# A change to a kernel

A Trainium2 kernel in Tile. Each change is traced through the code before it is run; then its result is given, and at the end why.

## The inputs

From the reference program:

~~~python
D_MODEL = 1024
BATCH = 1
SEQ = 512
DEPTH = 2
A_HEADS = 4
A_HEAD_DIM = 256
A_WIDTH = A_HEADS * A_HEAD_DIM
A_CHUNK = 64
CONV_WIDTH = 4
B_GROUPS = 4
B_GROUP_DIM = 256
B_WIDTH = B_GROUPS * B_GROUP_DIM
POOL_WINDOWS = (2, 4, 8, 16)
C_HEADS = 16
C_HEAD_DIM = 64
C_WIDTH = C_HEADS * C_HEAD_DIM
KV_RANK = 256
IDX_HEADS = 4
IDX_DIM = 64
TOP_K_MAX = 256
Q_BLOCK = 128
NUM_BUCKETS = 32
MAX_DISTANCE = 128
EPS = 1e-6
N_EVEN = (DEPTH + 1) // 2
N_ODD = DEPTH // 2
EVEN_SPLITS = (A_WIDTH, A_WIDTH, A_WIDTH, A_WIDTH, A_WIDTH, 2 * A_HEADS, B_WIDTH, B_WIDTH)
EVEN_IN = sum(EVEN_SPLITS)
ODD_SPLITS = (C_WIDTH, KV_RANK, IDX_HEADS * IDX_DIM, IDX_DIM, IDX_HEADS, C_WIDTH)
ODD_IN = sum(ODD_SPLITS)
N_MIXERS = 2
N_HEADS = 16
HEAD_DIM = 64
ATTN_WIDTH = N_HEADS * HEAD_DIM
A_KV_HEADS = 2
A_WINDOW = 128
B_KV_HEADS = 2
CMP_BLOCK = 32
CMP_STRIDE = 16
CMP_HIDDEN = 256
SEL_BLOCK = 64
SEL_TOPK = 16
SEL_LOCAL = 2
B_WINDOW = 512
REL_BUCKETS = 32
REL_MAX_DIST = 1024
def setup_inputs(seed=0):
    out = dict(first_inputs(seed))
    for name, value in second_inputs(seed + 1).items():
        if name != "x":
            out[name + "_2"] = value
    return out
def setup_inputs(seed=0):
    import zlib
    import numpy as np
    out = dict(_drawn_inputs(seed))
    spreads = {}
    factors = {'e_g_head': 5.278,
     'e_s_pool': 6.232,
     'o_norm': 4.941,
     'o_g_kv': 8.0,
     'o_g_q': 8.0,
     'o_g_k': 8.0,
     'attn_norm_2': 6.037,
     'a_b_qkv_2': 24.584,
     'a_sinks_2': 64.0,
     'a_b_o_2': 22.432,
     'b_cmp_pos_2': 200.0,
     'rel_table_2': 4.307,
     'ffn_norm_2': 8.0,
     'ffn_w_gu_2': 3.24,
     'ffn_w_down_2': 3.22,
     'b_w_in_2': 8.0,
     'b_cmp_w1_2': 8.0,
     'b_cmp_w2_2': 8.0,
     'b_w_o_2': 8.0}
    for name, (base, spread) in spreads.items():
        noise = np.random.default_rng([zlib.crc32(name.encode()), seed]).standard_normal(out[name].shape)
        drawn = base * np.exp(spread * noise) if base else spread * noise
        out[name] = jnp.asarray(drawn.astype(out[name].dtype))
    for name, factor in factors.items():
        out[name] = (out[name] * factor).astype(out[name].dtype)
    return out
~~~

## The kernel

This version passes the check below. Parts that the changes do not touch are left out, as marked.

~~~python
from contextlib import ExitStack
from itertools import chain
import numpy as np
import concourse.bass as bass
import concourse.tile as tile
from concourse import mybir
from concourse._compat import with_exitstack
F32 = mybir.dt.float32
F32R = mybir.dt.float32r
BF16 = mybir.dt.bfloat16
AF = mybir.ActivationFunctionType
ALU = mybir.AluOpType
AX = mybir.AxisListType.X
P = 128
# ... lines 15 to 21 left out
def f32(ap):
    return ap.bitcast(F32)
@with_exitstack
def kernel_body(ctx: ExitStack, tc: tile.TileContext, a: dict, out: bass.AP, upto: int = 9, start: int = 1):
# ... lines 26 to 30 left out
    wg = ctx.enter_context(tc.tile_pool(name="wg", bufs=1))
# ... lines 32 to 34 left out
    nar = ctx.enter_context(tc.tile_pool(name="nar", bufs=4))
# ... lines 36 to 44 left out
    def V(name, i=0, n=1, rows=slice(None)):
        o = VEC[name][0] + i
        return vec[rows, o:o + n]
    def C(name, i=0, n=None, rows=slice(None)):
        o, w = CST[name]
        return cst[rows, o + i:o + (w if n is None else i + n)]
# ... lines 51 to 63 left out
    banks = ctx.enter_context(tc.tile_pool(name="banks", bufs=1, space=bass.MemoryType.PSUM))
# ... lines 65 to 68 left out
        return banks.tile([P, T], F32, tag=f"b{i}", name=name)
    def set_banks(**roles):
# ... lines 71 to 73 left out
        psum["dense"] = psum["mm"]
    def use_mm(*roles):
        psum["mm"] = psum["dense"] + [i for r in roles for i in psum[r]]
    def ps_mm(name):
        return bank(min(psum["mm"], key=used.index), name)
    def ps_at(name, role="at"):
# ... lines 80 to 91 left out
        raw, = wtile("raw", 1024, F32, ("raw",))
# ... lines 93 to 111 left out
        pe.matmul(ps, wh, xh, start=first, stop=False)
        pe.matmul(ps, wh, xl, start=False, stop=False)
        pe.matmul(ps, wl, xh, start=False, stop=last)
    def dense(src, xh, xl, name="mm", M=P, w=None, mid=None, among=()):
# ... lines 116 to 129 left out
        with tc.issue_after(mid().ins) if mid else ExitStack():
# ... lines 131 to 181 left out
    def open_layer(name, raw, hl, tmps, roles, tw=T, weng=None):
        wpool["l"] = weng or [dve]
        es = ExitStack()
        set_banks(**roles)
        if raw or hl:
            wpool["ext"] = es.enter_context(tc.tile_pool(name=name + "w", bufs=1))
        wpool["raw"], wpool["hl"], wpool["nraw"], wpool["nhl"] = raw, hl, -1, -1
        lp = es.enter_context(tc.tile_pool(name=name, bufs=1))
        tp = es.enter_context(tc.tile_pool(name=name + "t", bufs=tmps))
        def tmp(nm, w=T):
            return tp.tile([P, tw], F32, tag="t", name=nm)[:, :w]
        return es, lp, tmp
# ... lines 194 to 209 left out
    def norm_split(n, k, gname, goff=0):
# ... lines 211 to 214 left out
        dve.scalar_tensor_tensor(l, X[k], g, f32(h), op0=ALU.mult, op1=ALU.subtract)
# ... lines 216 to 224 left out
    def rsqrt_cols(ps, scale, eps, n):
        v = nar.tile([P, 16], F32, tag="rv", name="rv")
        dve.tensor_scalar(v[:, :n], ps, scale, eps, op0=ALU.mult, op1=ALU.add)
# ... lines 228 to 243 left out
    def norm_bcast(n):
        pb, last = bcast_cols(lambda b: n.rtm[:, b:b + 1].to_broadcast([P, P]), "nrb")
# ... lines 246 to 256 left out
    def even():
        es, lp, tmp = open_layer("l1", 1, 3, 13, dict(mm=4, at=4), T + 16)
# ... lines 259 to 273 left out
        def proj(m, M=P, name="pj", mid=None, among=()):
            return dense(a["w_even"][m - 1], n.xh, n.xl, name, M, mid=mid, among=among)
        hg = lp.tile([P, 8], F32, name="hg")
        dve.tensor_scalar(hg, V("e_g_head", 0, 8), 0.5, None, op0=ALU.mult)
        hs = lp.tile([P, 8], F32, name="hs")
        dve.tensor_scalar(hs, V("e_s_pool", 0, 8), 0.5, None, op0=ALU.mult)
# ... lines 280 to 287 left out
        use_mm("at")
        gi, gf, ls, gF, gg, gM = (tmp("g4")[0:4] for j in range(6))
        ones4 = C("ones", 0, 1, rows=slice(0, 4)).to_broadcast([4, T])
        sc = dram.tile([4, T], F32, name="mscr")
        gcol = lp.tile([P, 32], F32, name="gcol")
        def gates(gt):
            for g, bias, o in ((gi, "b_i", 0), (gf, "b_f", 4)):
# ... lines 295 to 297 left out
                dve.tensor_scalar(g, ps[:4], V(bias, rows=slice(0, 4)), None, op0=ALU.add)
# ... lines 299 to 302 left out
            dve.tensor_tensor_scan(gF, ones4, ls, 0.0, op0=ALU.mult, op1=ALU.add)
            dve.tensor_sub(gg, gi, gF)
            dve.tensor_tensor_scan(gM, ones4, gg, 0.0, op0=ALU.mult, op1=ALU.max)
# ... lines 306 to 314 left out
        def conv_silu(ps, m, h, l):
# ... lines 316 to 320 left out
            for j in range(1, 4):
                dve.scalar_tensor_tensor(c, pre[:, 1 + j:1 + j + T], V("conv", j * 16 + m), c,
                                         op0=ALU.mult, op1=ALU.add)
            th = tmp("th")
            act.activation(th, c, AF.Tanh, scale=0.5)
            dve.scalar_tensor_tensor(th, th, 1.0, c, op0=ALU.add, op1=ALU.mult)
            split(h, l, th)
        def silu2(ps):
# ... lines 329 to 333 left out
            dve.scalar_tensor_tensor(s, th, 1.0, z, op0=ALU.add, op1=ALU.mult)
# ... lines 335 to 346 left out
        def v_tile_gates():
# ... lines 348 to 364 left out
            for b in range(NB):
                r = n.rtm[:, b:b + 1]
                dve.tensor_scalar(gt[:, b], pv[b][:, 256:], r, None, op0=ALU.mult)
# ... lines 368 to 390 left out
        def scores(h, r):
# ... lines 392 to 395 left out
            W = []
            for b in range(NB):
# ... lines 398 to 407 left out
                dve.scalar_tensor_tensor(wf, ps, 1.0 / 64, D, op0=ALU.mult, op1=ALU.mult)
                wh = lp.tile([P, w], F32R, tag=f"wh{b}", name="wh")
# ... lines 410 to 417 left out
        def values(h, r, W, so):
            vh, vl = r["v"]
            A = []
            ss = tmp("ss")
            for i in range(2):
                ps = ps_at("num")
                for b in range(NB):
                    vs = slice(i * P, (i + 1) * P)
                    mm3(ps[:, b * P:], vh[:, b, vs], vl[:, b, vs], *W[b], b == 0, b == NB - 1)
                av = tmp("av")
                dve.scalar_tensor_tensor(av, so[i], 1.0, ps, op0=ALU.add, op1=ALU.mult)
                A.append(av)
                if i == 0:
                    act.activation(ss, av, AF.Square)
                else:
                    s2 = tmp("cv")
                    act.activation(s2, av, AF.Square)
                    dve.tensor_add(ss, ss, s2)
            pq = ps_at("nq")
            among = []
            for x, of in enumerate((r["sum"], ss)):
                for b in range(NB):
                    among.append(lambda b=b, x=x, of=of: pe.matmul(
                        pq[:, 8 * x + 2 * b:8 * x + 2 * b + 2], of[:, b * P:(b + 1) * P], ones2, start=True, stop=True))
            pool_in(h, 0, [lambda: None] * 4 + among)
            nq = nar.tile([P, 16], F32, tag="nq", name="nq", bufs=2)
            dve.tensor_copy(nq, pq[:, :16])
            d = nar.tile([P, 4], F32, tag="den", name="den")
            dve.scalar_tensor_tensor(d, nq[:, 0:8:2], -1.0, nq[:, 0:8:2], op0=ALU.mult, op1=ALU.max)
            dve.tensor_max(d, d, gcol[:, 16 + h:32:4])
            dve.tensor_mul(d, d, d)
            dve.tensor_scalar(d, d, 4 * EPS, None, op0=ALU.mult)
            v = nar.tile([P, 4], F32, tag="hv", name="hv")
            dve.scalar_tensor_tensor(v, nq[:, 8:16:2], 1.0 / 256, d, op0=ALU.mult, op1=ALU.add)
            R = nar.tile([P, 4], F32, tag="hr", name="hr")
            pool.tensor_tensor(R, v, mhalf[:, :4], op=ALU.pow)
            pb = bcast_cols(lambda b: R[:, b:b + 1].to_broadcast([P, P]), "hrb")[0]
            RBh = tmp("RBh")
            act.copy(RBh, pb)
            return A, RBh
# ... lines 458 to 461 left out
        def finish_a(h, A, RBh, sz):
            for i in range(2):
                m = 2 * h + i
                dve.scalar_tensor_tensor(A[i], A[i], hg[:, m:m + 1], RBh, op0=ALU.mult, op1=ALU.mult)
# ... lines 466 to 470 left out
        def pool_in(g, i, among=()):
# ... lines 472 to 486 left out
            dve.scalar_tensor_tensor(q, cur[:, 16:], 1.0 / win, u[:, 16:], op0=ALU.mult, op1=ALU.subtract)
# ... lines 488 to 495 left out
        def pool_out(g, i):
# ... lines 497 to 504 left out
            dve.scalar_tensor_tensor(t, ps, hs[:, m:m + 1], s, op0=ALU.mult, op1=ALU.mult)
# ... lines 506 to 538 left out
        for h in range(4):
            more = h < 3
            W = scores(h, R[h])
# ... lines 542 to 547 left out
            A, RBh = values(h, R[h], W, so)
# ... lines 549 to 567 left out
            wo += wout(h)
        run_steps(wo, [a["w_odd"][m] for m in (4, 2)])
        es.close()
        return nx
    rsc = []
    ahead = const.tile([16, P], F32, name="ahead")
    pool.memset(ahead, -NEG)
    tab = const.tile([32, 2, 16], F32, name="tab")
    nc.scalar.dma_start(tab, a["tables"])
    def bias_rows(tmp, after=None):
        with tc.issue_after(after.ins) if after is not None else ExitStack():
            write_bias(tmp)
    def write_bias(tmp):
        for i in range(2):
            oh = tmp("oh")[:32]
            nc.scalar.dma_start(oh, a["onehot"][:, i])
            ps = ps_at("rb")
            pe.matmul(ps[:16], tab[:, i], oh, start=True, stop=True)
            rv = tmp("rv")[:16]
            act.activation(rv, ps[:16], AF.Identity, scale=-1.0)
            sc = dram.tile([P, 16, 640], F32, name=f"rsc{i}")
            sv = sc.rearrange("p h z -> h p z")
            nc.scalar.dma_start(sv[:, :, :T], rv[:, None, :].to_broadcast([16, P, T]))
            nc.scalar.dma_start(sv[:, :, T:], ahead[:, None, :].to_broadcast([16, P, P]))
            rsc.append(sc)
    def strip_ap(i, h, nh, x0, w):
        s = rsc[i]
        return bass.AP(tensor=s.tensor, offset=s.offset + 127 + x0 + h * 640,
                       ap=[[16 * 640 - 1, P], [640, nh], [1, w]])
    def attend(half, lp, qk, strip, probs, mask=None, gate=None, lbufs=2):
        i0 = 2 * half
        W0, nb = (i0 + 1) * P, i0 + 2
        W = 2 * W0 + P
        LL = lp.tile([P, W], F32, tag=f"L{half}", name="L", bufs=lbufs)
        sm = nar.tile([P, 8], F32, tag="sm", name="sm", bufs=8)
        Ls, lgs = [], []
        for ii in range(2):
            i, S = i0 + ii, W0 + ii * P
            if ii == 0 or half:
                bank = ps_at("lg", "lg")
            lg = bank[:, 0:S] if half or not ii else bank[:, P:P + S]
            masked = mask is not None and mask[i] is not None
            qk(lg, i, S, not masked)
            if masked:
                pe.matmul(lg, identb, mask[i], start=False, stop=True)
            lgs.append(lg)
        for ii, lg in enumerate(lgs):
            L = LL[:, ii * W0:ii * W0 + lg.shape[1]]
            dve.tensor_tensor_reduce(L, lg, strip[:, (1 - ii) * P:], 1.0, -NEG, op0=ALU.add, op1=ALU.min,
                                     accum_out=sm[:, ii:ii + 1])
            act.activation(L, L, AF.Exp, scale=-1.0, bias=sm[:, ii:ii + 1], accum_out=sm[:, 2 + ii:3 + ii])
# ... lines 619 to 625 stand in the diff
                (dve if ii == half else pool).tensor_scalar(Ls[ii], Ls[ii], sm[:, 4 + ii:5 + ii], gate(i0 + ii),
                                                            op0=ALU.mult, op1=ALU.mult)
        yield
        ph, pl = probs()
        order = [(b, ii) for b in range(nb) for ii in range(2) if ii or b < nb - 1]
        for o in range(0, len(order), 4):
            pt = ps_at("pt")
            blocks = order[o:o + 4]
            for x, (b, ii) in enumerate(blocks):
                pe.transpose(pt[:, x * P:(x + 1) * P], Ls[ii][:, b * P:(b + 1) * P], ident)
            w = len(blocks) * P
            d = slice(o * P, o * P + w)
            act.copy(ph[:, d], pt[:, :w])
            dve.tensor_sub(pl[:, d], pt[:, :w], f32(ph[:, d]))
        yield
    def prob_tiles(lp, half, heads, bufs):
        W = 3 * P if half == 0 else 7 * P
        return [lp.tile([P, heads, W], F32R, tag=f"p{x}{half}", name="p" + x, bufs=bufs) for x in "hl"]
    def attend_values(dst, half, vv, probs, start, stop):
        nb = 2 * half + 2
        for b in range(nb):
            w = P if b == nb - 1 else 256
            for x, p in enumerate(probs):
                pe.matmul(dst[:, :, 256 - w:], vv(b), p[:, :, 256 * b:256 * b + w], start=start and x + b == 0,
                          stop=stop and x == 1 and b == nb - 1)
    def qk2r(qd, k, half):
        def f(lg, i, S, stop):
            o = (i - 2 * half) * P
            pe.matmul(lg, qd[:, 0, o:o + P], k[:, :S], start=True, stop=False)
            pe.matmul(lg, qd[:, 1, o:o + P], k[:, :S], start=False, stop=stop)
        return f
    def qk2(q, k):
        def f(lg, i, S, stop):
            bs = slice(i * P, (i + 1) * P)
            pe.matmul(lg, q[:, bs], k[0][:, :S], start=True, stop=False)
            pe.matmul(lg, q[:, bs], k[1][:, :S], start=False, stop=stop)
        return f
    def stack_heads(qs, t, eng):
        for r in range(2):
            hi, lo = slice(64 * r, 64 * r + 64), slice(64 - 64 * r, 128 - 64 * r)
            act.copy(qs[r][hi], t[hi])
            eng.tensor_sub(qs[r][lo], t[hi], f32(qs[r][hi]))
    def gather_pair(p, o, half, tmp):
        t = tmp("ol")
        act.copy(t[0:64], p[64:128])
        for r in range(2):
            c = slice(256 * r, 256 * r + 256)
            dve.tensor_add(o[64 * r:64 * r + 64, 256 * half:256 * half + 256], p[0:64, c], t[0:64, c])
    def odd(n):
        es, lp, tmp = open_layer("l2", 0, 0, 5, dict(mm=2, at=2, lg=2, po=2), weng=[pool])
        use_mm("lg", "po")
        def rt(name):
            return (lp.tile([P, T], F32R, tag="rh", name=name + "h", bufs=9),
                    lp.tile([P, T], F32R, tag="rl", name=name + "l", bufs=9))
        def evac(ps):
            t = tmp("ev")
            dve.tensor_mul(t, ps, n.RB)
            return t
        def proj(m, done):
            def run(w):
                ps = ps_mm("pj")
                for k, _ in enumerate(parts(ps, w, n.xh, n.xl)):
                    if k < KD - 1:
                        yield
                done(ps)
                yield
            return (lambda: wload(a["w_odd"][m], 1024)), run
        gqk = lp.tile([P, 1], F32, name="gqk")
        dve.scalar_tensor_tensor(gqk, V("o_g_q"), -0.125, V("o_g_k"), op0=ALU.mult, op1=ALU.mult)
        zero = C("zero").to_broadcast([P, T])
        Z = {}
        def index_keys(pk):
            ki = Z["ki"] = rt("ki")
            kf = tmp("kf")
            dve.tensor_mul(kf[0:64], pk[0:64], n.RB[0:64])
            dve.tensor_mul(kf[64:128], pk[0:64], n.RB[0:64])
            split(ki[0], ki[1], kf)
            wt = Z["wt"] = tmp("wt")
            dve.tensor_mul(wt[0:4], pk[64:68], n.RB[64:68])
        wi = lp.tile([P, 16], F32, name="wi")
        def index_weights():
            pw = ps_at("wi")
            for b in range(NB):
                pe.transpose(pw[:, 4 * b:4 * b + 4], Z["wt"][0:4, b * P:(b + 1) * P], ident[:4, :4])
            dve.tensor_scalar(wi, pw[:, :16], 1.0 / 16, None, op0=ALU.mult)
        qi = []
        def index_query(ps):
            t = evac(ps)
            r = rt("qi")
            stack_heads(r, t, (dve, dve)[len(qi) // 2])
            qi.extend(r)
        def score_tiles():
            l0 = lp.tile([P, 384], F32, tag="L0", name="s0", bufs=2)
            l1 = lp.tile([P, 896], F32, tag="L1", name="s1", bufs=2)
            return {1: l0[:, :256], 2: l1[:, 512:], 3: l1[:, :512]}
        bufA, bufB = score_tiles(), score_tiles()
        def score(i, h):
            S = (i + 1) * P
            sc = bufA[i]
            ps = ps_at("is")[:, :S]
            for x in range(2):
                pe.matmul(ps, qi[h][:, i * P:S], Z["ki"][x][:, :S], start=x == 0, stop=x == 1)
            r = tmp("rl", S)
            act.activation(r, ps, AF.Relu)
            dve.scalar_tensor_tensor(sc, r, wi[:, 4 * i + h:4 * i + h + 1], sc if h else zero[:, :S],
                                     op0=ALU.mult, op1=ALU.add)
# ... lines 732 to 735 left out
        def topk(*blocks):
# ... lines 737 to 739 left out
                    src, dst = cur[i]
                    m8 = nar.tile([P, 8], F32, tag="m8", name="m8")
                    dve.max(m8, src)
                    dve.match_replace(dst, m8, src, SENT)
                    cur[i] = dst, src
                yield
            for i in blocks:
                masks[i] = lp.tile([P, (i + 1) * P], BF16, name=f"mask{i}")
                dve.tensor_scalar(masks[i], cur[i][0], -2e38, 2.0 ** 100, op0=ALU.is_gt, op1=ALU.mult)
        cs = []
        ckv = []
        def latent(ps):
            t = evac(ps)
            cs.append(t)
            if len(cs) == 1:
                Z["ss"] = tmp("ss")
                act.activation(Z["ss"], t, AF.Square)
            else:
                s2 = tmp("s2")
                act.activation(s2, t, AF.Square)
                dve.tensor_add(Z["ss"], Z["ss"], s2)
        def latent_stat():
            ps = ps_at("cst")
            for b in range(NB):
                pe.matmul(ps[:, 2 * b:2 * b + 2], Z["ss"][:, b * P:(b + 1) * P], ones2, start=True, stop=True)
            Z["rc"] = rsqrt_cols(ps[:, 0:8:2], 1.0 / 256, EPS, NB)
        def latent_norm():
            rc = Z["rc"]
            pb = bcast_cols(lambda b: rc[:, b:b + 1].to_broadcast([P, P]), "crb")[0]
            for j in range(2):
                dve.scalar_tensor_tensor(cs[j], cs[j], V("o_g_kv", j), pb, op0=ALU.mult, op1=ALU.mult)
                r = rt("ckv")
                split(r[0], r[1], cs[j], pool)
                ckv.append(r)
        def head_scale(ps, name, pre):
            sm = nar.tile([P, 16], F32, tag="hs", name="hs")
            tt = [tmp(name) for x in range(2)]
            for x in range(2):
                act.copy(tt[x], ps[x])
            for x in range(2):
                sq = tmp("hsq")
                if pre is None:
                    act.activation(sq, tt[x], AF.Square)
                else:
                    for y in range(2):
                        act.activation(sq[:, 256 * y:256 * y + 256], tt[x][:, 256 * y:256 * y + 256], AF.Square,
                                       scale=pre[:, 2 * x + y:2 * x + y + 1])
                dve.tensor_reduce(sm[:, 8 * x:8 * x + 8], sq.rearrange("p (h d) -> p h d", d=64), axis=AX, op=ALU.add)
            r = rsqrt_cols(sm, 1.0 / 64, EPS, 16)
            if pre is not None:
                r4 = r[:, :16].rearrange("p (b h) -> p b h", b=NB)
# ... lines 791 to 797 stand in the diff
            def run():
                tiles = Z[src, g]
                ps = ps_at("tf")
                for b in range(NB):
                    pe.transpose(ps[:, b * P:(b + 1) * P], tiles[b][:, j * P:(j + 1) * P], ident)
                r = rt(src)
                if scale is None:
                    split(r[0], r[1], ps)
                else:
                    for x in range(2):
                        hi, lo = slice(64 * x, 64 * x + 64), slice(64 - 64 * x, 128 - 64 * x)
                        act.activation(r[x][hi], ps[hi], AF.Identity, scale=scale[hi])
                        dve.scalar_tensor_tensor(r[x][lo], ps[hi], scale[hi], f32(r[x][hi]), op0=ALU.mult,
                                                 op1=ALU.subtract)
                dst.setdefault(g, []).append(r)
            return run
        def mid(item, fns):
            def run(w):
                for i, x in enumerate(item[1](w)):
                    if i in fns:
                        fns[i]()
                    yield
            return item[0], run
        def latent_tm(ps, w):
            for b in range(NB):
                d = ps[b // 2][:, b % 2 * 256:b % 2 * 256 + 256]
                for k in range(2):
                    bs, o = slice(b * P, (b + 1) * P), k * 256
                    pe.matmul(d, ckv[k][0][:, bs], w[0](o, 256), start=k == 0, stop=False)
                    pe.matmul(d, ckv[k][0][:, bs], w[1](o, 256), start=False, stop=False)
                    pe.matmul(d, ckv[k][1][:, bs], w[0](o, 256), start=False, stop=k == 1)
                yield b
        def keys(g):
            def run(w):
                ps = [ps_mm("pk") for x in range(2)]
                for b in latent_tm(ps, w):
                    if b == NB - 1:
                        Z["kt", g] = head_scale(ps, "kt", None)
                    yield
            return (lambda: wload(a["w_uk"][g], 512)), run
        def values(g):
            def run(w):
                ps = [ps_mm("pv") for x in range(2)]
                v = vv[g] = lp.tile([P, NB, 4, P], F32R, tag="vv", name="vv", bufs=2)
                for b in latent_tm(ps, w):
                    if b % 2:
                        p4 = ps[b // 2].rearrange("p (b h d) -> p b h d", b=2, d=64)
                        act.copy(v[:, b - 1:b + 1, :, 0:64], p4)
                        dve.tensor_sub(v[:, b - 1:b + 1, :, 64:], p4, f32(v[:, b - 1:b + 1, :, 0:64]))
                    yield
            return (lambda: wload(a["w_uv"][g], 512)), run
        def queries(g):
            def run(ch):
                ps = [ps_mm("pq") for x in range(2)]
                for k in range(KD):
                    w = [c(k % 4 * 256, 256) for c in ch[k // 4]]
                    for b in range(NB):
                        d = ps[b // 2][:, b % 2 * 256:b % 2 * 256 + 256]
                        bs = slice(b * P, (b + 1) * P)
                        pe.matmul(d, n.xh[k][:, bs], w[0], start=k == 0 and b % 2 == 0, stop=False)
                        pe.matmul(d, n.xh[k][:, bs], w[1], start=False, stop=False)
                        pe.matmul(d, n.xl[k][:, bs], w[0], start=False, stop=k == KD - 1 and b % 2 == 1)
                        if k == KD - 1 and b == NB - 1:
                            Z["qt", g] = head_scale(ps, "qt", n.rtm)
                        if b % 2:
                            yield
            return (lambda: [wload(a["w_oq"][g, j], 1024) for j in range(2)]), run
        th = {}
        def zgate(m):
            def done(ps):
                z = evac(ps)
                t = th[m] = lp.tile([P, T], F32, tag="th", name="th", bufs=6)
                act.activation(t, z, AF.Tanh, scale=0.5)
                dve.scalar_tensor_tensor(t, t, 1.0, z, op0=ALU.add, op1=ALU.mult)
            return proj(5 + m, done)
        nx = Norm()
        Y = []
        def out_part(g, c):
            def run(w):
                for m in range(4 * c, 4 * c + 4):
                    ps = ps_mm("wo")
                    for k in range(2):
                        o = (m % 4 * 2 + k) * P
                        mm3(ps, w[0](o, P), w[1](o, P), Y[2 * g + k][0], Y[2 * g + k][1], k == 0, k == 1)
                        if k == 0:
                            yield
                    add_res(m, ps)
                    if g == 3:
                        norm_add(nx, m, "attn_norm", 0)
                    yield
            return (lambda: wload(a["w_oout"][g, c], 1024)), run
        with tc.manual_schedule(engines={pe.engine}):
            w = [wload(a["w_odd"][m], 1024) for m in (4, 2)]
            ps = [ps_mm("pj") for m in range(2)]
            for k0, k1 in ((0, KD - 1), (KD - 1, KD)):
                for m, M in enumerate((68, P)):
                    for k in range(k0, k1):
                        mm3(ps[m][:M], w[m][0](k * P, M), w[m][1](k * P, M), n.xh[k], n.xl[k], k == 0, k == KD - 1)
            def q_t(g, j):
                return to_feature("qt", qT, g, None, j)
# ... lines 898 to 910 stand in the diff
            n.RB
            index_keys(ps[0])
            index_query(ps[1])
            f.fill(5)
            index_weights()
            top = topk(1)
            def rounds(k):
                for _ in range(k):
                    next(top, None)
            for h in range(4):
                score(1, h)
                f.fill(1)
            rounds(4)
            for i in (2, 3):
                for h in range(4):
                    score(i, h)
                    f.fill(1)
                    rounds(1)
            f.fill(3)
            latent_stat()
            for i in range(13):
                f.fill(1)
                rounds(1)
                if i == 2:
                    latent_norm()
            top = chain(top, topk(2, 3))
            for _ in range(56):
                f.fill(1)
                rounds(1)
            rounds(100)
            use_mm()
            units = [(0, j, half, r) for half in range(2) for j in range(2) for r in range(2)] + [(g, j, half, r) for g in range(1, 4) for j in range(2) for half in range(2) for r in range(2)]
            live, po, O, qd, pr = [], {}, {}, {}, {}
            def query_twice(s):
                if s in qd or s >= len(units) or len(qT.get(units[s][0], ())) <= units[s][1]:
# ... lines 946 to 957 stand in the diff
                    stp = lp.tile([P, w], F32, tag=f"stp{half}", name="stp", bufs=2)
                    nc.sync.dma_start(stp, strip_ap(0, 4 * g + 2 * j + r, 1, T - w, w))
                    def probs(s=s, half=half):
                        pr[s] = prob_tiles(lp, half, 1, 1)
                        return [p[:, 0] for p in pr[s]]
                    live.append(attend(half, lp, qk2r(qd.pop(s), kT[g][j][r], half), stp, probs,
# ... lines 964 to 970 stand in the diff
                    if r == 0:
                        po[g, j, half] = ps_at("po", "po")
                    attend_values(po[g, j, half][:, None, 256 * r:256 * r + 256], half,
                                  lambda b: vv[g][:, b, 2 * j + r], pr.pop(u), True, True)
                    if r:
                        if (g, j) not in O:
                            O[g, j] = lp.tile([P, T], F32, tag="o", name="o", bufs=2)
                        o, p = O[g, j], po[g, j, half]
                        gather_pair(p, o, half, tmp)
                        if half:
                            dve.scalar_tensor_tensor(o, o, 0.5, th[2 * g + j], op0=ALU.mult, op1=ALU.mult)
                            y = rt("y")
                            split(y[0], y[1], o, pool)
                            Y.append(y)
                if 2 <= s < len(units) + 2:
                    next(live[s - 2])
                f.fill(2.0 if s < 24 else 1.7)
            use_mm("lg", "po")
            f.fill(1000)
            run_steps([(l, lambda w, g=g: [None for _ in g(w)]) for l, g in [out_part(3, c) for c in range(2)]],
                      [a["w_aqkv"][m] for m in (8, 9)])
        es.close()
        return nx
    def token_values(vf, vv):
        ps = ps_at("tv")
        for b in range(NB):
            pe.transpose(ps[:, b * P:(b + 1) * P], vf[:, b * P:(b + 1) * P], ident)
        src = ps.rearrange("p (b h d) -> p b h d", b=NB, d=64)
        act.copy(vv[:, :, :, 0:64], src)
        dve.tensor_sub(vv[:, :, :, 64:], src, f32(vv[:, :, :, 0:64]))
    def dup_keys(kf, g, mk, tmp):
        t = tmp("kd")
        src = kf[64 * g:64 * g + 64]
        dve.tensor_copy(t[0:64], src)
        dve.tensor_copy(t[64:128], src)
        d = mk()
        split(d[0], d[1], t)
        return d
    def wout_part(arr, g, Y, kt, last, nx, gname, goff, bias=None):
        per = 8 // kt
        def step(c, w):
            h, l = w
            for j in range(per):
                ps = ps_mm("wo")
                for k in range(kt):
                    o = (j * kt + k) * P
                    mm3(ps, h(o, P), l(o, P), Y[k][0], Y[k][1], k == 0, k == kt - 1)
                m = per * c + j
                if bias is not None:
                    dve.scalar_tensor_tensor(X[m], ps, V(bias, m), X[m], op0=ALU.add, op1=ALU.add)
                else:
# ... lines 1022 to 1025 left out
    def swa(n):
        es, lp, tmp = open_layer("l3", 1, 2, 8, dict(mm=2, at=2, lg=2, po=2), weng=[pool])
# ... lines 1028 to 1037 left out
        dve.tensor_scalar(nsk, V("sinks", 0, 16), -1.0, None, op0=ALU.mult)
# ... lines 1039 to 1051 left out
        def keys(t):
            dve.tensor_scalar(t, t, V("a_b_qkv", 8), -0.125, op0=ALU.add, op1=ALU.mult)
            kd.extend(dup_keys(t, g, lambda: rt("kd"), tmp) for g in range(2))
        def values(t):
            dve.tensor_scalar(t, t, V("a_b_qkv", 9), None, op0=ALU.add)
            Q["v"] = t
# ... lines 1058 to 1064 left out
        def out_part(g, c):
            def run(w):
                h, l = w
                for m in (2 * c, 2 * c + 1):
                    ps = ps_mm("wo")
                    for k in range(4):
                        o = (m % 2 * 4 + k) * P
                        mm3(ps, h(o, P), l(o, P), Y[4 * g + k][0], Y[4 * g + k][1], k == 0, k == 3)
                        if k < 3:
                            yield
                    if g == 0:
                        dve.scalar_tensor_tensor(X[m], ps, V("a_b_o", m), X[m], op0=ALU.add, op1=ALU.add)
                    else:
                        add_res(m, ps)
                        norm_add(nx, m, "ffn_norm", 0)
                    yield
            return (lambda: wload(a["w_ao"][g, c], 1024)), run
        def unit(j, r, half):
            h, k, q = 2 * j + r, kd[j // 4], Q[j]
            lg = ps_at("lg", "lg")
            LL = lp.tile([P, T + 2], F32, tag="L", name="L", bufs=4)
            sm = nar.tile([P, 8], F32, tag="sm", name="sm", bufs=8)
            S0 = P if half == 0 else 256
            pool.tensor_copy(LL[:, S0:S0 + 258:257], nsk[:, h:h + 1].to_broadcast([P, 2]))
            where = ((0, S0), (S0, 256))
            for ii, (c0, S) in enumerate(where):
                i = 2 * half + ii
                bs, ks = slice(i * P, (i + 1) * P), slice(max(i - 1, 0) * P, (i + 1) * P)
                d = lg[:, c0:c0 + S]
                pe.matmul(d, q[r][:, bs], k[0][:, ks], start=True, stop=False)
                pe.matmul(d, q[r][:, bs], k[1][:, ks], start=False, stop=True)
            for ii, (c0, S) in enumerate(where):
                dve.tensor_tensor_reduce(LL[:, c0 + ii:c0 + ii + S], lg[:, c0:c0 + S], strip[:, h, 256 - S:], 1.0, -NEG,
                                         op0=ALU.add, op1=ALU.min, accum_out=sm[:, ii:ii + 1])
            dve.tensor_scalar(sm[:, 0:2], sm[:, 0:2], nsk[:, h:h + 1], None, op0=ALU.min)
            for ii, (c0, S) in enumerate(where):
                L = LL[:, c0 + ii:c0 + ii + S + 1]
                act.activation(L, L, AF.Exp, scale=-1.0, bias=sm[:, ii:ii + 1], accum_out=sm[:, 2 + ii:3 + ii])
            dve.reciprocal(sm[:, 6:8], sm[:, 2:4])
            for ii, (c0, S) in enumerate(where):
                L = LL[:, c0 + ii:c0 + ii + S]
                dve.tensor_scalar(L, L, sm[:, 6 + ii:7 + ii], None, op0=ALU.mult)
# ... lines 1107 to 1116 left out
        def pair_values(j, half):
            po = ps_at("po", "po")
            dst = po.rearrange("p (r c) -> p r c", r=2)
# ... lines 1120 to 1126 left out
            gather_pair(po, O[j], half, tmp)
# ... lines 1128 to 1131 left out
        with tc.manual_schedule(engines={pe.engine}):
            use_mm("lg")
            f = Filler([query(j) for j in range(8)] + [out_part(0, c) for c in range(4)])
# ... lines 1135 to 1144 left out
            for ps, done in zip(kv, (keys, values)):
# ... lines 1146 to 1167 left out
            last = [out_part(1, c) for c in range(4)]
            run_steps([(l, lambda w, g=g: [None for _ in g(w)]) for l, g in last], [a["w_gu0"][m] for m in (0, 1)])
        es.close()
        return nx
    def ffn(n, layer, gname, goff, after):
        es, lp, tmp = open_layer(f"f{layer}", 2, 4, 8, dict(mm=6, at=2))
        H = []
        nx = Norm()
        def hidden(j):
# ... lines 1177 to 1182 left out
            dve.scalar_tensor_tensor(th, th, 1.0, g, op0=ALU.add, op1=ALU.mult)
            u = tmp("u")
            dve.tensor_mul(u, pu, n.RB)
            dve.scalar_tensor_tensor(u, th, 0.5, u, op0=ALU.mult, op1=ALU.mult)
# ... lines 1187 to 1204 left out
        def down_out(k0, k1):
# ... lines 1206 to 1224 left out
            def rms(c, wd):
                pb, _ = bcast_cols(lambda b: nx.stat[:, b:b + 1].to_broadcast([P, P]), "nrb", wd // P, ps_mm)
# ... lines 1227 to 1270 left out
        es.close()
        return nx
    def nsa(n):
        es, lp, tmp = open_layer("l4", 0, 1, 5, dict(mm=1, at=3, lg=2, po=2), weng=[dve, pool])
# ... lines 1275 to 1292 left out
        def blocks(ps, kind):
# ... lines 1294 to 1301 left out
            for half in range(2):
# ... lines 1303 to 1305 left out
                for g in range(2):
                    pos = V("pos", 16 * kind + 8 * half, 8)
                    dve.tensor_add(zv[:, :, g, 0:31], Zv[:, :, g, half:half + 31],
                                   pos[:, :, None].to_broadcast([P, 8, 31]))
# ... lines 1310 to 1313 left out
        def hidden_bank(kind):
            Z["p", kind] = ps_at("hp", "po")
# ... lines 1316 to 1328 left out
        def gelu(kind, hp):
# ... lines 1330 to 1334 left out
            dve.tensor_scalar(s, s, 0.044715, 1.0, op0=ALU.mult, op1=ALU.add)
            dve.tensor_mul(s, s, x)
            act.activation(s, s, AF.Tanh, scale=0.7978845608028654)
            dve.scalar_tensor_tensor(s, s, 1.0, x, op0=ALU.add, op1=ALU.mult)
# ... lines 1339 to 1389 left out
                raw = lp.tile([P, 7 * P], F32, tag="L1", name="vgr", bufs=3)[:, :608]
# ... lines 1391 to 1395 left out
        def out_values_gates(b, ps):
            Gf = G.rearrange("p b h c -> p b (h c)")
            if b == 0:
                Z["hr"] = nar.tile([P, 16], F32, tag="hrt", name="hrt", bufs=1)
                dve.tensor_scalar(Z["hr"][:, :NB], n.rtm[:, :NB], 0.5, None, op0=ALU.mult)
            src, r = ps[:, :256].rearrange("p (h d) -> p h d", d=64), n.rtm[:, b:b + 1]
            act.activation(vv[:, b, :, 0:64], src, AF.Identity, scale=r)
            dve.scalar_tensor_tensor(vv[:, b, :, 64:], src, r, f32(vv[:, b, :, 0:64]), op0=ALU.mult, op1=ALU.subtract)
            act.activation(Gf[:, b], ps[:, 256:], AF.Tanh, scale=Z["hr"][:, b:b + 1])
            if b == NB - 1:
                Gf = G.rearrange("p b h c -> p (b h c)")
                dve.tensor_scalar(Gf, Gf, 1.0, 0.5, op0=ALU.add, op1=ALU.mult)
                for b in range(NB):
                    dve.tensor_scalar(G[:, b, :, 0], G[:, b, :, 0], C("valid", b, 1), None, op0=ALU.mult)
# ... lines 1410 to 1436 left out
        def cmp_probs(g, cb):
# ... lines 1438 to 1440 left out
            sm = nar.tile([P, 64], F32, tag="cs", name="cs", bufs=2)
            dve.tensor_reduce(sm[:, 0:16], L4, axis=AX, op=ALU.min)
            pool.tensor_sub(L4, L4, sm[:, 0:16, None].to_broadcast([P, 16, 32]))
            act.activation(L, L, AF.Exp, scale=-1.0)
            dve.tensor_reduce(sm[:, 16:32], L4, axis=AX, op=ALU.add)
            dve.reciprocal(sm[:, 32:48], sm[:, 16:32])
            dve.tensor_mul(sm[:, 32:48].rearrange("p (i h) -> p i h", i=NB),
                           sm[:, 32:48].rearrange("p (i h) -> p i h", i=NB), G[:, :, 4 * g:4 * g + 4, 0])
            pool.tensor_mul(L4, L4, sm[:, 32:48, None].to_broadcast([P, 16, 32]))
# ... lines 1450 to 1458 left out
        def out_part(g, c):
            def run(w):
                h, l = w
                for m in (2 * c, 2 * c + 1):
                    ps = ps_mm("wo")
                    for k in range(4):
                        o = (m % 2 * 4 + k) * P
                        mm3(ps, h(o, P), l(o, P), Y[4 * g + k][0], Y[4 * g + k][1], k == 0, k == 3)
                        if k < 3:
                            yield
                    add_res(m, ps)
                    if g == 1:
                        norm_add(nx, m, "ffn_norm", 8)
                    yield
            return (lambda: wload(a["w_bo"][g, c], 1024)), run
        use_mm("lg", "po")
        with tc.manual_schedule(engines={pe.engine}):
# ... lines 1476 to 1481 left out
            f = Filler([proj(2, key), proj(3, key)] + [call(lambda: hidden_bank(0))]
                       + [x for c in range(4) for x in (values_gates(c), hidden(0, c))]
                       + [query(0, 0), hidden(1, 0), call(lambda: hidden_t(0)), query(0, 1), hidden(1, 1), call(compressed_keys), hidden(1, 2), hidden(1, 3)]
                       + [query(g, j) for g in range(1, 4) for j in range(2)] + [out_part(0, c) for c in range(4)])
# ... lines 1486 to 1492 left out
            def keys(g):
                kk[g] = [dup_keys(t, g, lambda: rt("kd"), tmp) for t in kf]
            f.fill(8)
            keys(0)
            st = {0: strips(0)}
            def pair_values(u):
                j, br, half = u // 4, u // 2 % 2, u % 2
                if br == 0:
                    po[half] = ps_at("po", "po")
                attend_values(po[half].rearrange("p (r c) -> p r c", r=2), half, lambda b: vv[:, b, 2 * br + j // 4],
                              pr.pop(u), br == 0, False)
            def pair_end(j, half):
                g, p, c = j // 2, po[half], slice(256 * half, 256 * half + 256)
# ... lines 1506 to 1519 left out
            live, po, O, pc, pr = [], {}, {}, {}, {}
# ... lines 1521 to 1527 left out
            for s in range(64 + 8):
                if s < 64:
# ... lines 1530 to 1533 left out
                    if s == 27:
                        keys(1)
# ... lines 1536 to 1565 left out
            use_mm("lg", "po")
            f.fill(1000)
            run_steps([(l, lambda w, g=g: [None for _ in g(w)]) for l, g in [out_part(1, c) for c in range(4)]],
                      [a["w_gu1"][m] for m in (0, 1)])
        es.close()
# ... lines 1571 to 1576 left out
    else:
        es, _, tmp = open_layer("b", 0, 0, 4, dict(mm=1, at=2))
        bias_rows(tmp)
        es.close()
# ... lines 1581 to 1612 left out
def _tiles(w, kt=None):
    K, O = w.shape
# ... lines 1615 to 1621 left out
def _mov(w, kt, f):
    K, O = w.shape
# ... lines 1624 to 1716 left out
~~~

## The check

Each version is built for the chip and then run in the instruction-level simulator with its race detector on. The run must end, and the outputs must be finite and agree with the reference within bounds. A version can fail by a data race, a semaphore race, a deadlock, NaN or inf, wrong values, a read of memory that it has not written, or a refusal by the build. The simulator fills memory that was never written with NaN and refuses most reads of bytes that still belong to an earlier tile. Tile gives a tile its slot at its first write; tiles of one tag take their slots in the order in which the code first writes them, while other ready work may be reordered; a deadlock over slots is found when the kernel is built. The race detector takes semaphore waits and drains, with what follows from them, as order. Queue order serves between TensorE's matmuls and transposes, except in the row-tile case below; on another engine it does not order a compute instruction's write after an earlier compute instruction's read, whatever the distance. It also counts as data races, when nothing orders them, two engines on one PSUM bank and 32-partition quadrant, reads included; two matmuls from different row tiles of one tiling mode into one bank and quadrant; and two Pool instructions in which different Q7 cores both read or both write the same 16 partitions, the cores being counted from each operand's start partition. A wait on an engine's compute instruction covers its earlier compute instructions. Most reads of SBUF or PSUM bytes last written under another tensor's name are refused, padding included.

## Change 1, to the kernel above

~~~diff
--- before.py
+++ after.py
@@ -619,7 +619,7 @@
             Ls.append(L)
         dve.reciprocal(sm[:, 4:6], sm[:, 2:4])
         if gate is None:
-            dve.tensor_scalar(Ls[0], Ls[0], sm[:, 4:5], None, op0=ALU.mult)
+            pool.tensor_scalar(Ls[0], Ls[0], sm[:, 4:5], None, op0=ALU.mult)
             act.activation(Ls[1], Ls[1], AF.Copy, scale=sm[:, 5:6])
         else:
             for ii in range(2):
@@ -791,7 +791,7 @@
                 dve.tensor_mul(r4, r4, pre[:, 0:NB, None].to_broadcast([P, NB, 4]))
             for x in range(2):
                 t8 = tt[x].rearrange("p (h d) -> p h d", d=64)
-                dve.tensor_mul(t8, t8, r[:, 8 * x:8 * x + 8, None].to_broadcast([P, 8, 64]))
+                pool.tensor_mul(t8, t8, r[:, 8 * x:8 * x + 8, None].to_broadcast([P, 8, 64]))
             return [t[:, o:o + 256] for t in tt for o in (0, 256)]
         kT, qT, vv = {}, {}, {}
         def to_feature(src, dst, g, scale, j):
@@ -898,13 +898,13 @@
             def k_t(g, j):
                 return to_feature("kt", kT, g, gqk, j)
             f = Filler([proj(3, index_query), proj(0, latent), proj(1, latent), queries(0), keys(0), zgate(0),
-                        mid(zgate(1), {2: q_t(0, 0), 5: q_t(0, 1)}), mid(zgate(2), {1: k_t(0, 0), 5: k_t(0, 1)}),
-                        values(0), zgate(3), zgate(4), zgate(5),
-                        keys(1), mid(queries(1), {11: k_t(1, 0), 15: k_t(1, 1)}), values(1), keys(2),
-                        mid(queries(2), {0: q_t(1, 0), 12: q_t(1, 1), 13: k_t(2, 0), 15: k_t(2, 1)}), values(2),
-                        mid(out_part(0, 0), {4: q_t(2, 0)}), mid(out_part(0, 1), {2: q_t(2, 1)}), keys(3),
-                        mid(queries(3), {10: k_t(3, 0), 11: k_t(3, 1)}), values(3),
-                        mid(out_part(1, 0), {2: q_t(3, 0), 4: q_t(3, 1)}), zgate(6), out_part(1, 1), zgate(7),
+                        zgate(1), mid(zgate(2), {1: q_t(0, 0), 5: q_t(0, 1)}),
+                        values(0), mid(zgate(3), {1: k_t(0, 0), 5: k_t(0, 1)}), zgate(4), zgate(5),
+                        queries(1), keys(1), values(1), mid(keys(2), {0: q_t(1, 0), 3: k_t(1, 0)}),
+                        mid(queries(2), {8: q_t(1, 1), 10: k_t(1, 1), 13: k_t(2, 0), 15: k_t(2, 1)}), values(2),
+                        mid(out_part(0, 0), {6: q_t(2, 0)}), mid(out_part(0, 1), {6: q_t(2, 1)}), queries(3), keys(3),
+                        mid(values(3), {2: q_t(3, 0)}), mid(out_part(1, 0), {3: k_t(3, 0), 7: k_t(3, 1)}),
+                        mid(zgate(6), {1: q_t(3, 1)}), out_part(1, 1), zgate(7),
                         out_part(2, 0), out_part(2, 1)])
             n.rtm
             f.fill(7)
@@ -946,12 +946,14 @@
                     return
                 g, j, half, r = units[s]
                 rows = slice(64 * r, 64 * r + 64)
-                t = qd[s] = lp.tile([P, 2, 256], F32R, tag="qd", name="qd", bufs=2)
+                t = qd[s] = lp.tile([P, 2, 256], F32R, tag="qd", name="qd", bufs=3)
                 for y in range(2):
                     for x in range(2):
-                        pool.tensor_copy(t[64 * x:64 * x + 64, y], qT[g][j][y][rows, 256 * half:256 * half + 256])
+                        nc.sync.dma_start(f32(t[64 * x:64 * x + 64, y]), f32(qT[g][j][y][rows, 256 * half:256 * half + 256]))
+            query_twice(0)
             for s in range(len(units) + 3):
                 query_twice(s)
+                query_twice(s + 1)
                 if s < len(units):
                     g, j, half, r = units[s]
                     w = 256 * (half + 1)
@@ -964,7 +966,7 @@
                                        masks, lbufs=2))
                     next(live[s])
                 f.fill(2 if s < 24 else 1.4)
-                query_twice(s + 1)
+                query_twice(s + 2)
                 if s >= 3:
                     u = s - 3
                     g, j, half, r = units[u]
~~~

### Trace

1. The diff, in order:
 - `attend`: with `gate is None`, the scaling of `Ls[0]` by `sm[:, 4:5]` moves from VectorE to Pool (tags `L0`/`L1`, SBUF).
 - `head_scale`: the multiply of `t8` by broadcast `r` moves to Pool. It touches two tiles of tag `t` and one of `nar`.
 - Filler list: `queries`, `keys`, `q_t` and `k_t` are placed differently. This touches tag `t`, `rh`/`rl`, the `mm` and `at` banks, and PE order.
 - `qd`: bufs goes from 2 to 3, and the fill goes from Pool copies to `nc.sync.dma_start` through `f32` views.
 - `query_twice` is called for 0, `s + 1` and `s + 2`.

2. Pool scaling in `attend`. `Ls[0]` is SBUF and `sm[:, 4:5]` is SBUF; no operand is in PSUM, so Pool may run it. `act.activation(L, L, AF.Exp, ...)` and `dve.reciprocal` come before, and `pe.transpose(... Ls[ii] ...)` after. All go through tile names, so Tile places the waits. In and out use the same partitions 0 to 127, so each Q7 core keeps its own 16. Closed.

3. Pool multiply in `head_scale`. `tt[x]` was filled by `act.copy(tt[x], ps[x])`, so it is in SBUF; `r` is from `nar`. Both operands start at partition 0 and `[P, 8, 64]` matches on both sides. The op is legal and ordered by Tile.

4. `qd` by DMA. Source rows are `64*r` to `64*r+63` and the destination rows are `64*x` to `64*x+63`, with 256 contiguous elements. Four DMAs fill all of `t[:, 0:2, :]`. The dtype is F32 on both sides, so there is no cast and HWDGE may carry it. The destination keeps its own name. Readers are the matmuls in `qk2r`, behind Tile's waits. Are three slots enough? At trip s, `query_twice(s)` and `(s + 1)` run before `qd.pop(s)`, then `(s + 2)` runs after the matmuls of s. Live are s+1 and s+2, plus s being finished: three. Closed for slots. Whether the builder objects to F32R bytes written through an F32 view is not shown in the printed lines.

5. Rates of the filler. `proj` and `zgate` yield 8 times, `queries` 16 (two per k, 8 values of k), `keys` and `values` 4 (one per b), `out_part` 8. Fills before `use_mm()` are 7+5+4+8+3+13+56 = 96. Items up to `zgate(5)` are 3*8 + 16 + 4 + 3*8 + 4 + 3*8 = 96. The unit therefore matches one yield, and `queries(1)` begins in the unit loop, after `use_mm()`. There `psum["mm"] = psum["dense"]`, and `open_layer(..., dict(mm=2, ...))` gives it 2 banks.

6. Is each `qT`/`kT` ready for its unit? Each trip with s < 24 fills 2 + 2 = 4. Unit 8 (g=1, j=0) attends after 32 yields. `q_t(1, 0)` falls at yield 16+4+4+1 = 25 and `k_t(1, 0)` at 28. Unit 10 (j=1) attends after 40. `q_t(1, 1)` falls at 28+9 = 37 and `k_t(1, 1)` at 39. These arrive in time.

7. Slots of tag `t`. `open_layer("l2", 0, 0, 5, ...)` gives `tp` bufs 5, and every `tmp` has `tag="t"`. `head_scale` takes two (`tt`) plus a short `hsq`. The returned tiles are read by `to_feature`: `pe.transpose(..., tiles[b][:, j * P:(j + 1) * P], ident)` for all four b. Each `tt` holds two b, and both j=0 and j=1 read it. So each pair stays live until the j=1 call.

8. First group after the change: `queries(0)` 2, `keys(0)` 2, `hsq` 1, total 5. `zgate(0)` and `zgate(1)` add one `evac` tile each in turn at their ends: 4+1 = 5. `q_t(0, 1)` frees two at index 5 of `zgate(2)`, and `k_t(0, 1)` frees two in `zgate(3)`. This fits exactly.

9. Middle group: `queries(1)` takes 2, `keys(1)` takes 2 plus `hsq`, total 5. `values(1)` takes none. Then comes `mid(keys(2), {0: q_t(1, 0), 3: k_t(1, 0)})`. At index 0, `q_t(1, 0)` frees nothing, since j=1 is still to be read. `mid` calls `fns[i]()` only after the generator has reached yield i. In `keys`, `head_scale(ps, "kt", None)` runs at `b == NB - 1`, before yield 3. So it precedes even `k_t(1, 0)`. Live then: qt1 two, kt1 two. kt2 needs two more: 6 of 5, and `hsq` makes 7.

10. Could the sixth simply wait? `act.copy(tt[1], ps[1])` of `keys(2)` needs a slot freed by the transposes of `q_t(1, 1)` (index 8 of `queries(2)`) or of `k_t(1, 1)` (index 10). PE runs in code order under `tc.manual_schedule(engines={pe.engine})`. Before index 8, `queries(2)` takes both `mm` banks by `ps_mm("pq")`, and at k=0, b=2 writes `ps[1]`. Both banks were taken by `keys(2)` as `pk`, and `banks` has bufs 1. The bank of `pk[1]` is released only when `act.copy(tt[1], ps[1])` has read it. So the copy waits for a slot, the slot for the `q_t(1, 1)` transposes, those for the earlier `queries(2)` matmul on PE, and that matmul for the copy. The circle is closed.

11. Does another order escape? Tiles of one tag are first written in code order, and the PE order is fixed, so reordering ACT, VectorE or Pool work frees nothing. As a check on the counting, the old list: `keys(1)` 2, `queries(1)` 2 + `hsq` = 5 at index 15, then `k_t(1, 1)` frees two. Next `keys(2)`: qt1 2 + kt2 2 + `hsq` = 5. Then `q_t(1, 1)` at 12 frees two before `queries(2)` ends: 5. The old list never needs a sixth.

12. Remaining places. In the new list at index 15 of `queries(2)`: kt2 2 + qt2 2 + `hsq` = 5. `queries(3)` follows `q_t(2, 1)`, and `keys(3)` makes 5. These fit; only `keys(2)` exceeds.

13. Weighing. The Pool moves and the DMA fill close by Tile's waits. The slot circle at `keys(2)` holds on every schedule and is met while the build assigns slots, ahead of any run. The forecast is a deadlock over tag `t`.

Verdict before the run: it deadlocks (chance of passing: 5 in 100).

### Result

The version deadlocked.

~~~text
DeadlockException: Deadlock detected!
Tile stp_6379 (needed by I-6380, InstDMACopy from kernel.py::961) is waiting for a slot of tag 'stp0' of pool 'l2' (bufs=2); all of that tag's slots are held by stp_6018, stp_6096.
Tile L_5940 (needed by I-5950, InstCustomDveAnt from kernel.py::616) is waiting for a slot of tag 'L1' of pool 'l2' (bufs=2); all of that tag's slots are held by L_5735, L_5809.
Tile kt_5912 (needed by I-5914, InstTensorCopy from kernel.py::778) is waiting for a slot of tag 't' of pool 'l2t' (bufs=5); all of that tag's slots are held by kt_5717, kt_5718, kt_5911, qt_5624, qt_5625.
Tile stp_6301 (needed by I-6302, InstDMACopy from kernel.py::961) is waiting for a slot of tag 'stp1' of pool 'l2' (bufs=2); all of that tag's slots are held by stp_5938, stp_6186.
Tile pq_5964 (needed by I-5971, InstMatmult from kernel.py::857) is waiting for a slot of tag 'b7' of pool 'banks' (bufs=1); all of that tag's slots are held by pk_5847.
Tile qd_6134 (needed by I-6135, InstDMACopy from kernel.py::952) is waiting for a slot of tag 'qd' (without tag= or offset=, a tile's tag is its name) of pool 'l2' (bufs=3); all of that tag's slots are held by qd_5869, qd_5977, qd_6047.
Tile raw_6396 (needed by I-6397, InstDMACopy from kernel.py::93) is waiting for a slot of tag 'raw' (without tag= or offset=, a tile's tag is its name) of pool 'wg' (bufs=2); all of that tag's slots are held by raw_5957, raw_6320.
Tile wh_5959 (needed by I-5961, InstTensorCopy from kernel.py::98) is waiting for a slot of tag 'wh' (without tag= or offset=, a tile's tag is its name) of pool 'wg' (bufs=4); all of that tag's slots are held by wh_5828, wh_5832, wh_5838, wh_5842.
If the tiles on a line above must be live at the same time, raise bufs= for their tag or give some of them another tag.
  line 1714, in kernel: with tile.TileContext(nc, schedule_with_timeline_sim=True) as tc:
~~~

## Trying a fix

Steps 9 and 10 found it: `kt_5912` is the sixth tile of `t` (bufs=5), behind `qt_5624`, `qt_5625`, `kt_5717`, `kt_5718`, `kt_5911`; `pq_5964` waits for `b7`, held by `pk_5847`. Both `q_t(1, ...)` calls must precede the `head_scale` of `keys(2)`; `values(1)` has room.

~~~diff
--- before.py
+++ after.py
@@ -901,6 +901,6 @@
                         zgate(1), mid(zgate(2), {1: q_t(0, 0), 5: q_t(0, 1)}),
                         values(0), mid(zgate(3), {1: k_t(0, 0), 5: k_t(0, 1)}), zgate(4), zgate(5),
-                        queries(1), keys(1), values(1), mid(keys(2), {0: q_t(1, 0), 3: k_t(1, 0)}),
-                        mid(queries(2), {8: q_t(1, 1), 10: k_t(1, 1), 13: k_t(2, 0), 15: k_t(2, 1)}), values(2),
+                        queries(1), keys(1), mid(values(1), {1: q_t(1, 0), 3: q_t(1, 1)}), mid(keys(2), {3: k_t(1, 0)}),
+                        mid(queries(2), {10: k_t(1, 1), 13: k_t(2, 0), 15: k_t(2, 1)}), values(2),
                         mid(out_part(0, 0), {6: q_t(2, 0)}), mid(out_part(0, 1), {6: q_t(2, 1)}), queries(3), keys(3),
                         mid(values(3), {2: q_t(3, 0)}), mid(out_part(1, 0), {3: k_t(3, 0), 7: k_t(3, 1)}),
~~~

Both `qt` tiles of group 1 are free before `keys(2)`, whose peak becomes two old `kt`, two new and `hsq`: five. The earlier `q_t(1, 1)` takes its `rh`/`rl` slot sooner; about six are held there, and the peak at `k_t(2, 1)` stays nine of nine. That exact fit, and the F32R tile filled by DMA through an F32 view, which the deadlock kept from running, are the remaining risks. Chance of passing: 80 in 100.

The patched version passed the check.

The run confirms that the slot circle is gone; the patched version was not run on a chip. The patch cures the fault and keeps the rest of the change, giving up only the late places of two calls. "must precede" is too strong: running both `k_t(1, ...)` calls before that `head_scale` would also free two tiles. The forecast's `rh`/`rl` counts rest on the left-out `Filler` and are not shown by a pass.

## Why change 1 failed

The deciding rule is that a tag has `bufs` slots, given at first write and in code order, and that a slot returns only after the last use of its tile. The check's text gives the first part; the message shows the second, since tiles still to be read hold all five slots. Before the change `keys(1)` stood ahead of `queries(1)`, whose `mid` ran both `k_t(1, ...)` calls, so the old keys were read before the `head_scale` of `keys(2)`. The patch restores such a read with the queries instead.

On a chip. The build stops while the instructions are being ordered, so no program exists and nothing reaches a chip.

The trace in hindsight. One detail is false, in step 6: for g ≥ 1 the list `units` runs over `half` and `r` inside `j`, so units 8 to 11 are j=0 and the first unit with j=1 is unit 12, which attends after 48 yields and not unit 10 after 40. The true deadline is later, so that step's conclusion stands. Steps 9 and 10 decided it. Steps 5 and 6 took one fill unit as one yield. `Filler` is left out, so that is a guess, backed by 96 against 96; the finding needs the queue's order and one PSUM bank shared by `pk` and `pq`, which the message shows with `b7`. The counts in steps 7 to 12 leave out the short `tmp("ol")` tile of `gather_pair`, also tag `t`, which does not change the finding. Step 4's doubt about F32R bytes written through an F32 view is settled for the check: the patched version keeps those DMAs and builds. It also keeps both moves to Pool and the three `qd` slots, so the closures of steps 2 to 4 hold there.

To carry over. When a change reorders producers and their delayed consumers, count the live tiles of the shared tag at each producer, up to the consumer that frees them. Then check whether that consumer must follow work that itself waits for the blocked producer, as here a matmul in the fixed TensorE order that needs the producer's own PSUM bank.
